# Stick-breaking attention pipeline: value product spread over four steps per head-pair group, with new value and output lags

A Trainium2 kernel in raw Bass, reviewed for correctness before it was run.

## The reference

~~~python
import jax, jax.numpy as jnp
from jax import lax
import numpy as np
D_MODEL = 1024
BATCH = 1
SEQ = 1024
DEPTH = 1
MEM_LEN = 256
D_MIX = D_MODEL
SB_HEAD_DIM = 64
SB_WIDTH = D_MIX // 2
SB_HEADS = SB_WIDTH // SB_HEAD_DIM
POOL_WIDTH = D_MIX - SB_WIDTH
POOL_WINDOWS = (2, 4, 8, 16)
POOL_GROUPS = len(POOL_WINDOWS)
POOL_GROUP_DIM = POOL_WIDTH // POOL_GROUPS
IN_COLS = 3 * SB_WIDTH + POOL_WIDTH
Q_BLOCK = 128
MEM_HEADS = 4
MEM_HEAD_DIM = D_MODEL // MEM_HEADS
D_FF = 256 * ((8 * D_MODEL // 3 + 255) // 256)
FFN_RESIDUAL_WEIGHT = 0.5
EPS = 1e-6
kernel_name = "hybrid_stickbreaking_pool_macaron_layer"
def rmsnorm(x, g):
    xf = x.astype(jnp.float32)
    xf = xf * lax.rsqrt(jnp.mean(xf * xf, axis=-1, keepdims=True) + EPS)
    return xf.astype(x.dtype) * g
def swiglu(h, w_gate, w_up, w_down):
    return (jax.nn.silu(h @ w_gate) * (h @ w_up)) @ w_down
def stick_breaking_attention(q, k, v):
    S = q.shape[2]
    scale = q.shape[-1] ** -0.5
    outs = []
    for i in range(S // Q_BLOCK):
        q0 = i * Q_BLOCK
        kv_len = q0 + Q_BLOCK
        q_blk = q[:, :, q0:kv_len]
        k_pre = k[:, :, :kv_len]
        v_pre = v[:, :, :kv_len]
        z = jnp.einsum("bhqd,bhkd->bhqk", q_blk, k_pre).astype(jnp.float32) * scale
        q_pos = q0 + jnp.arange(Q_BLOCK)
        k_pos = jnp.arange(kv_len)
        strict = k_pos[None, :] < q_pos[:, None]
        log_rest = jnp.where(strict, jax.nn.log_sigmoid(-z), 0.0)
        suffix = lax.cumsum(log_rest, axis=3, reverse=True) - log_rest
        a = jnp.where(strict, jnp.exp(jax.nn.log_sigmoid(z) + suffix), 0.0)
        outs.append(jnp.einsum("bhqk,bhkd->bhqd", a.astype(v.dtype), v_pre))
    return jnp.concatenate(outs, axis=2)
def causal_multiscale_pool(u):
    B, S, _ = u.shape
    uf = u.astype(jnp.float32).reshape(B, S, POOL_GROUPS, POOL_GROUP_DIM)
    cs = jnp.concatenate([jnp.zeros_like(uf[:, :1]), jnp.cumsum(uf, axis=1)], axis=1)
    pos = jnp.arange(S)
    pooled = []
    for g, w in enumerate(POOL_WINDOWS):
        hi = cs[:, 1:, g]
        lo = cs[:, jnp.maximum(pos + 1 - w, 0), g]
        count = jnp.minimum(pos + 1, w).astype(jnp.float32)
        pooled.append((hi - lo) / count[None, :, None])
    pooled = jnp.stack(pooled, axis=2)
    return (pooled - uf).astype(u.dtype)
def memory_cross_attention(h, mem_n, w_q, w_kv, w_o):
    B, S, _ = h.shape
    M = mem_n.shape[1]
    q = (h @ w_q).reshape(B, S, MEM_HEADS, MEM_HEAD_DIM)
    kv = (mem_n @ w_kv).reshape(B, M, 2, MEM_HEADS, MEM_HEAD_DIM)
    k, v = kv[:, :, 0], kv[:, :, 1]
    s = jnp.einsum("bshd,bmhd->bhsm", q, k).astype(jnp.float32) * (MEM_HEAD_DIM ** -0.5)
    p = jax.nn.softmax(s, axis=-1).astype(v.dtype)
    o = jnp.einsum("bhsm,bmhd->bshd", p, v).reshape(B, S, D_MODEL)
    return o @ w_o
def parallel_head_group_mixer(h, w_in, w_pool, pool_scale, w_out):
    B, S, _ = h.shape
    proj = h @ w_in
    q, k, v, u = jnp.split(proj, [SB_WIDTH, 2 * SB_WIDTH, 3 * SB_WIDTH], axis=-1)
    to_heads = lambda t: t.reshape(B, S, SB_HEADS, SB_HEAD_DIM).transpose(0, 2, 1, 3)
    o_sb = stick_breaking_attention(to_heads(q), to_heads(k), to_heads(v))
    o_sb = o_sb.transpose(0, 2, 1, 3).reshape(B, S, SB_WIDTH)
    pooled = causal_multiscale_pool(u)
    o_pool = jnp.einsum("bsgc,gcd->bsgd", pooled, w_pool).reshape(B, S, POOL_WIDTH) * pool_scale
    return jnp.concatenate([o_sb, o_pool], axis=-1) @ w_out
def setup_inputs(seed: int = 0) -> dict:
    key = jax.random.key(seed)
    ks = jax.random.split(key, 24)
    def dense(k, shape, fan_in):
        return jax.random.normal(k, shape, jnp.float32) * fan_in ** -0.5
    def gain(k, shape):
        return 1.0 + 0.02 * jax.random.normal(k, shape, jnp.float32)
    L, D = DEPTH, D_MODEL
    return {
        "x": jax.random.normal(ks[0], (BATCH, SEQ, D), jnp.float32),
        "mem": jax.random.normal(ks[1], (BATCH, MEM_LEN, D), jnp.float32),
        "ffn1_norm": gain(ks[2], (L, D)),
        "ffn1_w_gate": dense(ks[3], (L, D, D_FF), D),
        "ffn1_w_up": dense(ks[4], (L, D, D_FF), D),
        "ffn1_w_down": dense(ks[5], (L, D_FF, D), D_FF),
        "mix_norm": gain(ks[6], (L, D)),
        "w_in": dense(ks[7], (L, D, IN_COLS), D),
        "w_pool": dense(ks[8], (L, POOL_GROUPS, POOL_GROUP_DIM, POOL_GROUP_DIM), POOL_GROUP_DIM),
        "pool_scale": gain(ks[9], (L, POOL_WIDTH)),
        "w_out": dense(ks[10], (L, D_MIX, D), D_MIX),
        "mem_q_norm": gain(ks[11], (L, D)),
        "mem_kv_norm": gain(ks[12], (L, D)),
        "mem_w_q": dense(ks[13], (L, D, D), D),
        "mem_w_kv": dense(ks[14], (L, D, 2 * D), D),
        "mem_w_o": dense(ks[15], (L, D, D), D),
        "ffn2_norm": gain(ks[16], (L, D)),
        "ffn2_w_gate": dense(ks[17], (L, D, D_FF), D),
        "ffn2_w_up": dense(ks[18], (L, D, D_FF), D),
        "ffn2_w_down": dense(ks[19], (L, D_FF, D), D_FF),
        "final_norm": gain(ks[20], (D,)),
    }
def reference(x, mem, ffn1_norm, ffn1_w_gate, ffn1_w_up, ffn1_w_down, mix_norm, w_in, w_pool,
              pool_scale, w_out, mem_q_norm, mem_kv_norm, mem_w_q, mem_w_kv, mem_w_o,
              ffn2_norm, ffn2_w_gate, ffn2_w_up, ffn2_w_down, final_norm):
    for l in range(DEPTH):
        x = x + FFN_RESIDUAL_WEIGHT * swiglu(rmsnorm(x, ffn1_norm[l]), ffn1_w_gate[l], ffn1_w_up[l], ffn1_w_down[l])
        x = x + parallel_head_group_mixer(rmsnorm(x, mix_norm[l]), w_in[l], w_pool[l], pool_scale[l], w_out[l])
        x = x + memory_cross_attention(rmsnorm(x, mem_q_norm[l]), rmsnorm(mem, mem_kv_norm[l]),
                                       mem_w_q[l], mem_w_kv[l], mem_w_o[l])
        x = x + FFN_RESIDUAL_WEIGHT * swiglu(rmsnorm(x, ffn2_norm[l]), ffn2_w_gate[l], ffn2_w_up[l], ffn2_w_down[l])
    return rmsnorm(x, final_norm)
_drawn_inputs = setup_inputs
def setup_inputs(seed=0):
    import zlib
    import numpy as np
    out = dict(_drawn_inputs(seed))
    spreads = {}
    factors = {'ffn1_norm': 6.43,
     'mix_norm': 4.202,
     'pool_scale': 5.936,
     'mem_q_norm': 8.0,
     'mem_kv_norm': 8.0,
     'ffn2_norm': 22.798,
     'final_norm': 8.691}
    for name, (base, spread) in spreads.items():
        noise = np.random.default_rng([zlib.crc32(name.encode()), seed]).standard_normal(out[name].shape)
        drawn = base * np.exp(spread * noise) if base else spread * noise
        out[name] = __import__('jax').numpy.asarray(drawn.astype(out[name].dtype))
    for name, factor in factors.items():
        out[name] = (out[name] * factor).astype(out[name].dtype)
    return out
~~~

## The kernel before

This version passed the check below.

Parts that the change does not touch are left out, as marked.

~~~python
from contextlib import ExitStack
import concourse.bass as bass
from concourse import mybir
ALU = mybir.AluOpType
ACT = mybir.ActivationFunctionType
F32 = mybir.dt.float32
F32R = mybir.dt.float32r
AX_X = mybir.AxisListType.X
P = 128
HALF = 512
EPS = 1e-6
POOL_WINDOWS = (2, 4, 8, 16)
PAD = max(POOL_WINDOWS)
def layer_program(nc, x, mem, ffn1_norm, ffn1_w_gate, ffn1_w_up, ffn1_w_down, mix_norm, w_in, w_pool,
                  pool_scale, w_out, mem_q_norm, mem_kv_norm, mem_w_q, mem_w_kv, mem_w_o,
                  ffn2_norm, ffn2_w_gate, ffn2_w_up, ffn2_w_down, final_norm, out):
    _, SEQ, D = x.shape
    MEM = mem.shape[1]
    F = ffn1_w_gate.shape[2]
    DC = D // P
    TC = SEQ // P
    HT = HALF // P
    FC = F // P
    PAIRS = FC // 2
    MC = MEM // P
    SBW = D // 2
    HEADS = SBW // 64
    SB_SCALE = 64 ** -0.5
    MHEADS = 4
    HD = D // MHEADS // P
    MEM_SCALE = (D // MHEADS) ** -0.5
    NG = len(POOL_WINDOWS)
    PAIR_ORDER = (0, 3, 1, 2)
    AT_BLOCKS = 24
    AT_FIRST = {0: 16, 3: 0, 1: 16, 2: 0}
    assert D == 1024 and SEQ == 2 * HALF and PAIRS == 11 and MC == 2
    ctx = ExitStack()
    with ctx:
        def sb(name, shape, dt=F32, into=ctx):
            return into.enter_context(nc.sbuf_tensor(name, shape, dt))
        def sem(name):
            return ctx.enter_context(nc.semaphore(name))
        ARENA = 220
# ... lines 44 to 60 left out
        QC = DC // 2
# ... lines 62 to 64 left out
        ORDER = (1, 6, 7, 2, 5, 4, 3)
# ... lines 66 to 156 left out
        PLACES = len(pool_hi)
# ... lines 158 to 160 left out
        BETAS = 5
# ... lines 162 to 174 left out
        q_spill_hi = nc.dram_tensor("q_spill_hi", [SBW, SEQ], F32).ap()
        q_spill_lo = nc.dram_tensor("q_spill_lo", [SBW, SEQ], F32).ap()
        k_spill_hi = nc.dram_tensor("k_spill_hi", [SBW, SEQ], F32).ap()
        k_spill_lo = nc.dram_tensor("k_spill_lo", [SBW, SEQ], F32).ap()
        h_spill = nc.dram_tensor("h_spill", [2, F, HALF], F32).ap()
        ps = ctx.enter_context(nc.psum_tensor("ps", [P, 8, HALF], F32))
# ... lines 181 to 198 left out
        BLOCKS = ("A11", "B11", "A21", "A22", "B12", "B22", "A12", "B21")
# ... lines 200 to 202 left out
        GATE_W, UP_W, DOWN_W = ((ffn1_w_gate[0], ffn2_w_gate[0]), (ffn1_w_up[0], ffn2_w_up[0]),
                                (ffn1_w_down[0], ffn2_w_down[0]))
        NM = 2 * PAIRS
        MATS = NM - 2
        def nth_product(r, m, p):
            return 7 * (MATS * r + m - 2) + ORDER.index(p) + 1
        SUMS = (5, 6, 7, 3)
# ... lines 210 to 219 left out
        QUARTERS = ("c11", "c21", "c12", "c22")
        HOME = {"c11": "c11", "c21": "s6", "c12": "s1", "c22": "s7"}
# ... lines 222 to 230 left out
        NTH = {0: 0, 2: 1, 3: 2, 4: 3, 5: 4, 6: 5}
        TMADE, TSPLIT = ("T1", "T3", "T2", "T4"), ("T2", "T1", "T3", "T4")
        C_SLOT = {(0, 0, 0): 1, (0, 0, 1): 6, (0, 1, 0): 7, (0, 1, 1): 2,
                  (1, 0, 0): 5, (1, 0, 1): 4, (1, 1, 0): 3, (1, 1, 1): 8}
        C_BANK = {(0, 0, 0): 0, (0, 0, 1): 2, (1, 0, 0): 1, (1, 0, 1): 3,
# ... lines 236 to 240 left out
        STEPS = 7 * PAIRS
        PRODUCTS = (1, 5, 6, 3, 7, 2, 4)
        USES = {1: ("A11", "B11", "A21"), 5: ("A21", "A22", "B12", "B11"), 6: ("A22", "A11", "B22", "B11"),
                3: ("A12", "A21", "B22"), 7: ("A11", "B22", "B12"), 2: ("A12", "B21"), 4: ("A22", "B21")}
        INTO = {1: (0, 1), 5: (1, 0), 6: (0, 0), 3: (0, 0), 7: (1, 0), 2: (0, 1), 4: (1, 1)}
        OPENS = (1, 5, 2)
        KH = (5, 6)
# ... lines 248 to 268 left out
        MADE = len(made_at)
# ... lines 270 to 301 left out
        TILE_ORDER = {12: (1, 0, 2, 3)}
# ... lines 303 to 306 left out
        ADDS_ALL = adds_before[14]
# ... lines 308 to 351 left out
        Y_BANK = (0, 2, 4, 6, 0, 2, 4, 6)
        BC_BANK = (6, 7, 6, 3, 2, 3, 2, 7)
        TOT_BANK = {2: 0, 3: 1, 4: 0, 5: 1, 6: 0, 7: 1}
        X_BY_ACT, X_BANKS = (6, 7, 4, 5), (1, 3, 4, 5)
        SQ_ORDER = {3: (5, 4, 6, 7, 0, 1, 2, 3)}
# ... lines 357 to 371 left out
        POOL_FIRST, POOL_AMONG = 4, ((0, 1), (1, 2), (2, 3), (3, 4))
        wi = w_in[0]
        A_TILES = [("q", 0), ("k", 0), ("u", 0), ("q", 1), ("u", 1), ("k", 1), ("u", 2), ("q", 2), ("u", 3),
# ... lines 375 to 385 left out
        for n, (kind, j) in enumerate(A_TILES):
# ... lines 387 to 392 left out
            else:
                a_work += [("unit", n, half, k + half) for half in range(2)]
                parts = range(2)
            a_units += [(kind, j, part) for part in parts]
            a_empty += [("unit", k + part) for part in parts]
            a_done.append(len(a_units) if parts else None)
            if n + 2 < len(A_TILES):
# ... lines 400 to 404 left out
        A_PROJ = len(a_units)
# ... lines 406 to 412 left out
            slot = 1 - slot if kind in ("q", "k") else slot
        a_bank, a_after, a_hi_of, ring, holds = [], [], [], 0, {}
        for k, (kind, j, part) in enumerate(a_units):
            if kind == "v":
                bank = (part + 4) % TC
            else:
                bank, ring = 4 + ring, (ring + 1) % 4
            a_after.append(holds.get(bank, 0))
            holds[bank] = k + 1
            if bank < 4:
                z_banks_free = k + 1
            a_bank.append(bank)
            a_hi_of.append(sum(u[0] not in ("u", "v") for u in a_units[:k]))
        mem_k, mem_v = mem_w_kv[0][:, 0:D], mem_w_kv[0][:, D:2 * D]
        b_source = {"out0": w_out[0], "out1": w_out[0], "mk": mem_k, "q0": mem_w_q[0], "q1": mem_w_q[0],
                    "o0": mem_w_o[0], "o1": mem_w_o[0]}
        def tiles(kind, lo, hi):
            return [("tile", kind, j) for j in range(lo, hi)]
        def xn_steps(q, lo, hi):
            return [("xn", q, c) for c in range(lo, hi)]
        B_STEPS = tiles("out0", 0, 1) + [("mem_rms",)] + tiles("out0", 1, 3) + [("memT",)] + tiles("out0", 3, DC)
        for j in range(0, DC, 2):
            B_STEPS += tiles("mk", j, j + 1) + [("tot", 4)] * (j == 0) + tiles("mk", j + 1, j + 2)
            B_STEPS += tiles("out1", j, j + 1) + [("bc", 4)] * (j == 0)
            B_STEPS += tiles("mv", j, j + 2) + xn_steps(4, j, j + 1)
            B_STEPS += tiles("out1", j + 1, j + 2) + xn_steps(4, j + 1, j + 2)
        B_STEPS += tiles("q0", 0, 1) + [("tot", 5)] + tiles("q0", 1, 2) + [("bc", 5)]
        for j in range(2, DC):
            B_STEPS += xn_steps(5, *((2 * j - 4, 2 * j - 2) if j < 4 else (j, j + 1))) + tiles("q0", j, j + 1)
        for h in range(MHEADS):
            B_STEPS += [("S", 0, h)] + tiles("q1", HD * h, HD * h + 1) + [("T", 0, h)]
            B_STEPS += tiles("q1", HD * h + 1, HD * (h + 1)) + [("PV", 0, h)]
        for h in range(MHEADS):
            B_STEPS += [("S", 1, h)] + tiles("o0", HD * h, HD * h + 1) + [("T", 1, h)]
            B_STEPS += tiles("o0", HD * h + 1, HD * (h + 1)) + [("PV", 1, h)]
        B_STEPS += tiles("o1", 0, 1) + [("tot", 6)] + tiles("o1", 1, 2) + [("bc", 6)]
        for j in range(2, DC - 2):
            B_STEPS += xn_steps(6, 2 * j - 4, 2 * j - 2) + tiles("o1", j, j + 1)
        B_STEPS += [("ffn",)] + tiles("o1", DC - 2, DC)
        B_TILES = [step for step in B_STEPS if step[0] == "tile"]
        b_tile = {step: n for n, step in enumerate(B_TILES)}
        ADDS = ("out0", "out1", "o0", "o1")
        b_first, b_hi_of, n_units, n_hi = {}, {}, 0, 0
        for step in B_STEPS:
            b_first[step] = n_units
            made = {"PV": HD, "tile": 1}.get(step[0], 0)
            if step[:2] == ("tile", "mv"):
                made = MC * (step[2] % 2)
            for k in range(n_units, n_units + made):
                b_hi_of[k] = n_hi
                n_hi += step[0] == "PV" or step[1] not in ADDS
            n_units += made
        def pv_step(w):
            return ("PV", w // MHEADS, w % MHEADS)
        M = HEADS * TC
        W = M // 4
        def tile_at(m):
            return 2 * (m // (2 * TC)) + m // 2 % 2, 2 * PAIR_ORDER[m // 4 % (TC // 2)] + m % 2
        def group_at(w):
            return w // (TC // 2), PAIR_ORDER[w % (TC // 2)]
        turns_before = [0]
        for m in range(M):
            turns_before.append(turns_before[-1] + tile_at(m)[1] // 4 + 1)
        z_bank, z_free_after = [], []
        holds = {}
        for m in range(M):
            i, first = tile_at(m)[1], (z_bank[-1][1] % 4 if m else 0)
            z_bank.append((first, first + i // 4 + 1))
            z_free_after.append(max([holds.get(b, -1) + 1 for b in range(*z_bank[m])]))
            holds.update((b, m) for b in range(*z_bank[m]))
        assert all(end <= 4 for _, end in z_bank)
        def long_tiles(m):
            return sum(tile_at(k)[1] >= 4 for k in range(m + 1))
        STILL_BANK = a_bank[A_PROJ + 4]
        TURN_BANKS = [b for b in (4, 5, 6) if b != STILL_BANK]
        assert STILL_BANK != 7
        def turns(m):
            i = tile_at(m)[1]
            return [(turns_before[m] + n, TURN_BANKS[(turns_before[m] + n) % 2], 4 * n, min(4 * n + 4, i + 1))
                    for n in range(i // 4 + 1)]
        turn_of = [(m, first) for m in range(M) for _, _, first, _ in turns(m)]
        def by_dve(m, first):
            return tile_at(m)[1] >= 4 and first == 0
        def turned(nth):
            m, first = turn_of[nth]
            return (s_aT_dve, long_tiles(m)) if by_dve(m, first) else (s_aT, m + 1)
        def aT_part(buf, m, lo_, hi_):
            h, i = tile_at(m)
            first = AT_FIRST[i // 2] + h % 2 * (i // 2 * 2 + 2)
            return buf[:, first + lo_:first + hi_, (m % 2) * P:(m % 2 + 1) * P]
        STICK_LAG, TURN_LAG, VALUE_LAG, OUT_LAG = 1, 4, 9, 11
        def next_splits(m, p):
            if m == NM - 1:
                return ()
            return (p,)
        EARLY = {5: 0, 4: 1, 3: 2}
        def adds_behind(r, e):
            g = max([g for g in range(13) if last_of[g] + (3 if g == 11 else 4) <= e], default=None)
            if g is None:
                return []
            n = e - last_of[g] - (3 if g == 11 else 4)
            at_once = 4 if g == 11 or (r == 1 and g == 12) else 2
            return [(g, *a) for a in ADDS_2[g][at_once * n:at_once * (n + 1)]]
        block = ctx.enter_context(nc.Block())
        @block.sync
        def _(sp):
            def x_load(t):
                sp.dma_start(x_rows[:, t, :], x[0, t * P:(t + 1) * P, :]).then_inc(s_x_in[t], 16)
            for t in range(HT):
                x_load(t)
            def raw_half(r, m, i):
                src = (GATE_W, UP_W)[m % 2][r]
                sp.dma_start(raw_in[m % 2][:, i], cols(src, m // 2 + PAIRS * i)).then_inc(p1_in[m % 2], 16)
            def raw_load(r, m):
                for i in range(2):
                    raw_half(r, m, i)
            def store(r, t, k):
                n = QUARTERS.index(k)
                half, f = n // 2, t + PAIRS * (n % 2)
                sp.wait_ge(p1_h, nth_quarter(r, t, k))
                sp.dma_start(h_spill[half, f * P:(f + 1) * P, :],
                             made_in[1][HOME[k]][:]).then_inc(p1_store[n], 16)
            def piece_load(r, name, kh, first, end):
                a, b = int(name[1]) - 1, int(name[2]) - 1
                k = first + (6 if kh and first < 5 else 0)
                f = k + PAIRS * (b if name[0] == "A" else a)
                rows = slice(f * P, (f + end - first) * P)
                src = (DOWN_W[r][rows, a * HALF:(a + 1) * HALF] if name[0] == "A" else h_spill[1 - b, rows, :])
                sp.dma_start(piece[name][:, first:end, :],
                             src.rearrange("(k p) n -> p k n", p=P)).then_inc(p2_in[name][first // 2], 16)
            def whole(r, name):
                for first, end in ((0, 2), (2, 4), (4, 5)):
                    piece_load(r, name, 0, first, end)
            def ffn_loads(r):
                sp.wait_ge(c_wlo, 8 * r + 4)
                raw_load(r, 2)
                store(r, 0, "c11")
                store(r, 0, "c21")
                sp.wait_ge(t_tlo, 16 * (r + 1))
                raw_load(r, 3)
                store(r, 0, "c12")
                store(r, 0, "c22")
                for t in range(1, PAIRS):
                    for m in (2 * t, 2 * t + 1):
                        if m + 2 < NM:
                            sp.wait_ge(p1_wlo, 7 * (MATS * r + m - 1))
                            raw_load(r, m + 2)
                    if t < PAIRS - 1:
                        for k in QUARTERS:
                            store(r, t, k)
                for done in p1_store:
                    sp.wait_ge(done, 16 * (PAIRS * r + KH[0]))
                last = NM - 1
                sp.wait_ge(p1_done, nth_product(r, last, 1))
                whole(r, "A11")
                sp.wait_ge(p1_done, nth_product(r, last, 6))
                whole(r, "B11")
                sp.wait_ge(p1_done, nth_product(r, last, 7))
                whole(r, "A21")
                store(r, PAIRS - 1, "c11")
                sp.wait_ge(p1_done, nth_product(r, last, 2))
                whole(r, "A22")
                sp.wait_ge(p1_done, nth_product(r, last, 5))
                whole(r, "B12")
                whole(r, "B22")
                store(r, PAIRS - 1, "c21")
                whole(r, "A12")
                for k in ("c12", "c22"):
                    store(r, PAIRS - 1, k)
                whole(r, "B21")
                for done in p1_store:
                    sp.wait_ge(done, 16 * PAIRS * (r + 1))
                for e in range(7 * KH[0]):
                    for name in BLOCKS:
                        used = [g for g in range(7) if name in USES[PRODUCTS[g]]]
                        slot = e - first_of[used[-1]]
                        if e == last_of[used[0]]:
                            sp.wait_ge(p2_lo, 2 * (STEPS * r + e + 1))
                            piece_load(r, name, 1, 5, 6)
                        if slot in (1, 3):
                            sp.wait_ge(p2_lo, 2 * (STEPS * r + e + 1))
# ... lines 594 to 777 left out
        def _(pe):
# ... lines 779 to 970 left out
                if t in (6, 7):
                    pe.wait_ge(s_y, t - 3)
                for c in range(DC):
                    mm = pe.transpose(ps[:, Y_BANK[t] + c // 4, (c % 4) * P:(c % 4 + 1) * P],
                                      xT[:, c, t * P:(t + 1) * P], ident[:])
                mm.then_inc(s_yT, 1)
            pe.wait_ge(s_gains, 1)
            ffn(0)
            def a_emptied(k):
                if a_after[k]:
                    pe.wait_ge(a_free, a_after[k])
            for step in a_work:
                if step[0] == "pair":
                    _, half, k = step
                    if half == 0:
                        pe.wait_ge(p2_add, max(added(0, 12, 3), added(0, 12, 0)))
                    pair([(ps[:, a_bank[k + n], :], lambda d, n=n: wa_hi[:, n, d, :],
                           lambda d, n=n: wa_lo[:, n, d, :], a_out, half) for n in range(2)],
                         [(a_lo, 1), (a_lo, 2)], 2 + half, DC if half == 0 else DC // 2,
                         {4: [lambda: norm_tot(3)], 6: [lambda: norm_bc(3)]} if half == 0 else {})
                elif step[0] == "unit":
                    _, n, half, k = step
                    pe.wait_ge(a_lo, n + 1)
                    a_emptied(k)
                    for d in range(DC):
                        mm = three(ps[:, a_bank[k], :], wa_hi[:, n % 2, d, :], wa_lo[:, n % 2, d, :],
                                   a_hi_t[half][:, d, :], a_lo_t[half][:, d, :], d == 0, d == DC - 1)
                    mm.then_inc(a_out, 1)
                else:
                    _, n, k = step
                    j = A_TILES[n][1]
                    pe.wait_ge(a_lo, n + 1)
                    for t in range(TC):
                        if j == 0:
                            a_emptied(k + t)
                        for e in range(2):
                            d = 2 * j + e
                            tt = slice(t % HT * P, (t % HT + 1) * P)
                            mm = three(ps[:, a_bank[k + t], :], a_hi_t[t // HT][:, d, tt], a_lo_t[t // HT][:, d, tt],
                                       v_wide(wa_hi, n % 2)[:, e], v_wide(wa_lo, n % 2)[:, e],
                                       d == 0, d == DC - 1)
                        if j == 3:
                            mm.then_inc(a_out, 1)
                    if j < 3:
                        mm.then_inc(a_half, 1)
            pe.wait_ge(s_wp, 1)
            def pool_map(k):
                _, g, half = a_units[k]
                a_emptied(k)
                pe.wait_ge(s_pl, k - A_PROJ + 1)
                three(ps[:, a_bank[k], :], wp_hi[:, g, :], wp_lo[:, g, :],
                      pool_hi[(k - A_PROJ) % PLACES], pool_lo[(k - A_PROJ) % PLACES], True, True).then_inc(a_out, 1)
            for k in pool_first:
                pool_map(k)
            def scores(m):
                h, i = tile_at(m)
                slot, g = (h // 2 + 1) % 2, h % 2
                if m % (2 * TC) in (0, 2):
                    pe.wait_ge(s_stack[slot][g], 96 * (h // 4 + 1))
                queries = q_stack[slot][:, g, i * P:(i + 1) * P]
                if z_free_after[m]:
                    pe.wait_ge(s_sig, 2 * z_free_after[m])
                n = (i + 1) * P
                for lo in range(0, n, HALF):
                    keys = slice(lo, min(n, lo + HALF))
                    z = ps[:, z_bank[m][0] + lo // HALF, 0:keys.stop - lo]
                    pe.matmul(z, queries, k_lo2[slot][:, g, keys], start=True, stop=False)
                    if keys.stop == n:
                        pe.matmul(ps[:, z_bank[m][0] + lo // HALF, i * P - lo:n - lo], ident_r, neg,
                                  start=False, stop=False)
                    mm = pe.matmul(z, queries, k_hi2[slot][:, g, keys], start=False, stop=True)
                mm.then_inc(s_z, 1)
            def turn(m):
                pe.wait_ge(s_a, m + 1)
                for nth, bank, first, end in turns(m):
                    if nth >= 2:
                        pe.wait_ge(*turned(nth - 2))
                    for j in range(first, end):
                        mm = pe.transpose(ps[:, bank, (j - first) * P:(j - first + 1) * P],
                                          beta[m % BETAS][:, j * P:(j + 1) * P], ident[:])
                    mm.then_inc(s_aT_ps, 1)
            def values(w, part):
                hp, b = group_at(w)
                if part == 0:
                    pe.wait_ge(s_aT, 4 * w + 4)
                    if b >= 2:
                        pe.wait_ge(s_aT_dve, long_tiles(4 * w + 3))
                    if w:
                        pe.wait_ge(s_o_free, w)
                n = 2 * b + 2
                for j in range(part * n // 2, (part + 1) * n // 2):
                    lo = P if j == n - 1 else 0
                    for g in range(2):
                        o = ps[64 * g:64 * (g + 1), 7, (w % 2) * 2 * P:(w % 2 + 1) * 2 * P]
                        mm = pe.matmul(o[:, lo:], v_all[:, j, hp * P + 64 * g:hp * P + 64 * (g + 1)],
                                       aT[:, AT_FIRST[b] + g * n + j, lo:], start=j == 0, stop=j == n - 1)
                if part:
                    mm.then_inc(s_o, 1)
            def tile(step):
                k = b_first[step]
                _, kind, j = step
                n = b_tile[step]
                pe.wait_ge(b_lo, n + 1)
                if kind == "mk" and j == 0:
                    pe.wait_ge(s_memT, DC)
                if kind == "o0" and j == 0:
                    pe.wait_ge(b_free, b_first[pv_step(MHEADS - 1)] + HD)
                if kind == "o1" and j == 0:
                    pe.wait_ge(b_free, b_first[pv_step(2 * MHEADS - 1)] + HD)
                if kind == "mv":
                    for t in range(MC):
                        if j % 2 == 0:
                            pe.wait_ge(b_free, k + t - 3)
                        for e in range(DC // 2):
                            d = DC // 2 * (j % 2) + e
                            tt = slice(t * P, (t + 1) * P)
                            mm = three(ps[:, 4 + (k + t) % 4, 0:2 * P], memT_hi[:, d, tt], memT_lo[:, d, tt],
                                       wide(wb_hi, n % 2)[:, e], wide(wb_lo, n % 2)[:, e],
                                       d == 0, d == DC - 1)
                        if j % 2:
                            mm.then_inc(b_out, 1)
                    if j % 2 == 0:
                        mm.then_inc(b_half, 1)
                    return
                if k >= 4:
                    pe.wait_ge(b_free, k - 3)
                bank = ps[:, 4 + k % 4, :]
                order = [*range(DC // 2, DC), *range(DC // 2)] if kind == "out0" else range(DC)
                for d in order:
                    ends = d == order[0], d == order[-1]
                    if n < 2 and d == DC // 2 - 1:
                        pe.wait_ge(s_o_free, W - 1 + n)
                    if kind == "mk":
                        mm = three(bank[:, 0:MEM], wb_hi[:, n % 2, d, :], wb_lo[:, n % 2, d, :],
                                   memT_hi[:, d, :], memT_lo[:, d, :], *ends)
                        continue
                    half = int(kind[-1])
                    if kind in ("q0", "q1") and j == 0:
                        pe.wait_ge(s_xn, DC * NTH[4 + half] + d + 1)
                    mm = three(bank, wb_hi[:, n % 2, d, :], wb_lo[:, n % 2, d, :],
                               a_hi_t[half][:, d, :], a_lo_t[half][:, d, :], *ends)
                mm.then_inc(b_out, 1)
            pe.wait_ge(a_free, z_banks_free)
            pe.wait_ge(s_neg, 2)
            pe.wait_ge(s_ident_r, 1)
            for s in range(M + OUT_LAG):
                if s < M:
                    scores(s)
                if s < len(pool_among):
                    for k in pool_among[s]:
                        pool_map(k)
                if s == TURN_LAG:
                    pe.wait_ge(a_free, len(a_units))
                if 0 <= s - TURN_LAG < M:
                    turn(s - TURN_LAG)
                if s == M + 4:
                    pe.wait_ge(s_scan, M)
                    tile(B_STEPS[0])
                if VALUE_LAG <= s < M + VALUE_LAG and (s - VALUE_LAG) % 4 < 2:
                    values(*divmod(s - VALUE_LAG, 4))
            pe.wait_ge(s_aT, M)
            pe.wait_ge(s_aT_dve, long_tiles(M - 1))
            pe.wait_ge(s_o_free, W - 4)
            for step in B_STEPS:
                k = b_first[step]
                if step[0] == "tile":
                    if step != B_STEPS[0]:
                        tile(step)
                elif step[0] == "memT":
                    pe.wait_ge(s_mem_scaled, MC)
                    for c in range(DC):
                        for t in range(MC):
                            mm = pe.transpose(ps[:, c // 2, c % 2 * MEM + t * P:c % 2 * MEM + (t + 1) * P],
                                              mem_rows[:, t, c * P:(c + 1) * P], ident[:])
                        mm.then_inc(s_memT_ps, 1)
                elif step[0] == "tot":
                    if step[1] == 4:
                        pe.wait_ge(s_memT_tmp, DC)
                    norm_tot(step[1])
                elif step[0] == "bc":
                    norm_bc(step[1])
                elif step[0] == "S":
                    _, half, h = step
                    w = half * MHEADS + h
                    pe.wait_ge(b_free, b_first[("tile", f"q{half}", HD * (h + 1) - 1)] + 1)
                    if w >= 1:
                        pe.wait_ge(s_exp, HT * w)
                    for t in range(HT):
                        tt = slice(t * P, (t + 1) * P)
                        for e in range(HD):
                            c = HD * h + e
                            mm = three(ps[:, t // 2, (t % 2) * MEM:(t % 2 + 1) * MEM],
                                       mq_hi[:, c, tt], mq_lo[:, c, tt], mk_hi[:, c, :], mk_lo[:, c, :],
                                       e == 0, e == HD - 1)
                    mm.then_inc(s_S, 1)
                elif step[0] == "T":
                    _, half, h = step
                    w = half * MHEADS + h
                    pe.wait_ge(s_prob, w + 1)
                    if w >= 1:
                        pe.wait_ge(s_pT, w)
                    for m in range(MC):
                        for t in range(HT):
                            mm = pe.transpose(ps[:, 2 + m, t * P:(t + 1) * P],
                                              prob[:, w % 2, t, m * P:(m + 1) * P], ident[:])
                    mm.then_inc(s_pT_ps, 1)
                elif step[0] == "PV":
                    _, half, h = step
                    w = half * MHEADS + h
                    pe.wait_ge(s_pT, w + 1)
                    for e in range(HD):
                        pe.wait_ge(b_free, k - 3)
                        ch = slice((HD * h + e) * P, (HD * h + e + 1) * P)
                        for m in range(MC):
                            mm = three(ps[:, 4 + k % 4, :], mv_hi[:, m, ch], mv_lo[:, m, ch],
                                       pT_hi[:, m, :], pT_lo[:, m, :], m == 0, m == MC - 1)
                        mm.then_inc(b_out, 1)
                        k += 1
            ffn(1)
            for t in range(HT, TC):
                y_turn(t)
        @block.scalar
        def _(act):
            def copy(to, src, scale=1.0):
                return act.activation(to, src, ACT.Copy, scale=scale)
            def square(q, c):
                nth = DC * (q - 2) + c
                if nth >= 2:
                    act.wait_ge(s_ssq, nth - 1)
                chunk = SQ_ORDER[q][c] if q in SQ_ORDER else c
                act.activation(squares[q // 4][:, nth % 2], xT[:, chunk, tok(q % 2)], ACT.Square).then_inc(s_sq, 1)
            def norm_std(q):
                act.wait_ge(s_var, q + 1)
                act.activation(std[:, q, :], var[:, q, :], ACT.Sqrt).then_inc(s_std, 1)
            def xn_hi(q, c):
                act.wait_ge(s_xn_tmp, DC * NTH[q] + c + 1)
                if q in (0, 6):
                    copy(t_hi["B11" if c < QC else "B21"][:, c % QC, :], b_keep[0][:, c, :]).then_inc(s_xn_hi, 1)
                else:
                    copy(a_hi_t[q % 2][:, c, :], xn_tmp[:, c % 2]).then_inc(s_xn_hi, 1)
            def weight_hi(r, m, p):
                if p in (1, 2, 4):
                    act.wait_ge(p1_in[m % 2], 32 * (PAIRS * r + m // 2 + 1))
                    src = wide_block(raw_block(m, p))
                else:
                    act.wait_ge(p1_sum, nth_sum(r, m, p))
                    src = st_at(m, p)
                if m > 2:
                    act.wait_ge(p1_done, nth_product(r, m - 1, p))
# ... lines 1220 to 1404 left out
            def empty(step):
# ... lines 1406 to 1412 left out
                k = step[1]
                kind, j, part = a_units[k]
                bank = ps[:, a_bank[k], :]
                if k == A_PROJ - 2:
# ... lines 1417 to 1420 left out
                if kind == "pool":
                    copy(a_hi_t[part][:, DC // 2 + j, :], bank,
                         scale=gains[:, GP + j:GP + j + 1]).then_inc(a_ehi, 1)
                    if k - A_PROJ + PLACES < 2 * NG:
# ... lines 1425 to 1438 left out
            def b_weight(n):
# ... lines 1440 to 1446 left out
                copy(wb_hi[:, n % 2], wb_raw[:, n % 2]).then_inc(b_hi, 1)
            for s in range(M + OUT_LAG):
                if s < M:
                    n = (tile_at(s)[1] + 1) * P
# ... lines 1451 to 1460 left out
                if s < len(pool_among):
                    for k in pool_among[s]:
                        empty(("unit", k))
                m = s - TURN_LAG
                if m == 0:
                    for slot in range(2):
                        act.wait_ge(s_spill[slot], 32 * (2 * SBW // P))
                if 0 <= m < M:
                    for nth, bank, first, end in turns(m):
# ... lines 1470 to 1474 left out
                        copy(aT_part(aT, m, first, end),
                             ps[:, bank, 0:(end - first) * P].rearrange("p (j t) -> p j t", t=P)).then_inc(s_aT, 1)
                if s >= OUT_LAG and (s - OUT_LAG) % 4 == 0:
                    w = (s - OUT_LAG) // 4
                    hp, b = group_at(w)
                    act.wait_ge(s_o, w + 1)
# ... lines 1481 to 1575 left out
        def _(dve):
# ... lines 1577 to 1876 left out
            def empty(step):
# ... lines 1878 to 1882 left out
                elif step[0] == "unit":
                    k = step[1]
                    kind, j, part = a_units[k]
                    bank = ps[:, a_bank[k], :]
                    if k == A_PROJ - 2:
                        for part_ in range(PLACES):
                            pool_lo_part(part_)
                    if kind == "u":
                        dve.wait_ge(a_out, k + 1)
                        if j:
                            dve.wait_ge(s_pooled, j)
                        dve.tensor_copy(u[:, PAD + part * HALF:PAD + (part + 1) * HALF], bank
                                        ).then_inc(a_free, 1)
                    elif kind == "v":
                        dve.wait_ge(a_out, k + 1)
                        dve.tensor_copy(v_all[:, part, :], bank).then_inc(a_free, 1)
                    else:
                        dve.wait_ge(a_ehi, a_hi_of[k] + 1)
                    if kind == "pool":
                        to = a_lo_t[part][:, DC // 2 + j, :]
                        dve.scalar_tensor_tensor(out=to, in0=bank, scalar=gains[:, GP + j:GP + j + 1],
                                                 in1=plain(a_hi_t[part][:, DC // 2 + j, :]), op0=ALU.mult,
                                                 op1=ALU.subtract).then_inc(a_free, 1)
                        if k - A_PROJ + PLACES < 2 * NG:
# ... lines 1907 to 1938 left out
            def stick(m):
# ... lines 1940 to 1942 left out
                dve.tensor_tensor_scan(r[:, ::-1], r[:, ::-1], ps[:, STILL_BANK, 0:1].broadcast_to([P, n]), 1.0,
                                       ALU.mult, ALU.bypass).then_inc(s_scan, 1)
            for s in range(M + OUT_LAG):
                if 0 <= s - STICK_LAG < M:
                    stick(s - STICK_LAG)
                if s < len(pool_among):
                    for k in pool_among[s]:
                        empty(("unit", k))
                m = s - TURN_LAG
                if m == 0:
                    for slot in range(2):
                        dve.wait_ge(s_spill[slot], 32 * (2 * SBW // P))
                if 0 <= m < M:
                    for nth, bank, first, end in turns(m):
# ... lines 1957 to 1961 left out
                        dve.tensor_copy(aT_part(aT, m, first, end),
                                        ps[:, bank, 0:(end - first) * P].rearrange("p (j t) -> p j t", t=P)
                                        ).then_inc(s_aT_dve, 1)
                if s > OUT_LAG and (s - OUT_LAG - 1) % 4 == 0:
                    w = (s - OUT_LAG - 1) // 4
                    hp, b = group_at(w)
                    cols_ = slice(b % 2 * 2 * P, (b % 2 + 1) * 2 * P)
# ... lines 1969 to 2078 left out
_INS = ["x", "mem", "ffn1_norm", "ffn1_w_gate", "ffn1_w_up", "ffn1_w_down", "mix_norm", "w_in", "w_pool",
        "pool_scale", "w_out", "mem_q_norm", "mem_kv_norm", "mem_w_q", "mem_w_kv", "mem_w_o",
        "ffn2_norm", "ffn2_w_gate", "ffn2_w_up", "ffn2_w_down", "final_norm"]
def kernel(**inputs):
# ... lines 2083 to 2087 left out
    for name in _INS:
        a = np.ascontiguousarray(inputs[name])
        arrays[f"in_{name}"] = a
        args.append(nc.dram_tensor(f"in_{name}", a.shape, mybir.dt.from_np(a.dtype), kind="ExternalInput").ap())
    shape = arrays["in_x"].shape
    args.append(nc.dram_tensor("out_y", shape, F32, kind="ExternalOutput").ap())
# ... lines 2094 to 2097 left out
~~~

## The change

The stick-breaking phase is a software pipeline in which each step issues scores, transposes of the weights, and part of the value product. The change cuts each group's value matmuls into four parts, one per step, where two steps used to carry halves and two carried none. This evens out TensorE work between score tiles. `VALUE_LAG` becomes 8 so that the first part follows directly after the group's last transpose. `OUT_LAG` becomes 12 so that the output is drained once the fourth part is done.

~~~diff
--- before.py
+++ after.py
@@ -499,9 +499,9 @@
         def aT_part(buf, m, lo_, hi_):
             h, i = tile_at(m)
             first = AT_FIRST[i // 2] + h % 2 * (i // 2 * 2 + 2)
             return buf[:, first + lo_:first + hi_, (m % 2) * P:(m % 2 + 1) * P]
-        STICK_LAG, TURN_LAG, VALUE_LAG, OUT_LAG = 1, 4, 9, 11
+        STICK_LAG, TURN_LAG, VALUE_LAG, OUT_LAG = 1, 4, 8, 12
         def next_splits(m, p):
             if m == NM - 1:
                 return ()
             return (p,)
@@ -1057,15 +1057,15 @@
                         pe.wait_ge(s_aT_dve, long_tiles(4 * w + 3))
                     if w:
                         pe.wait_ge(s_o_free, w)
                 n = 2 * b + 2
-                for j in range(part * n // 2, (part + 1) * n // 2):
+                for j in range(part * n // 4, (part + 1) * n // 4):
                     lo = P if j == n - 1 else 0
                     for g in range(2):
                         o = ps[64 * g:64 * (g + 1), 7, (w % 2) * 2 * P:(w % 2 + 1) * 2 * P]
                         mm = pe.matmul(o[:, lo:], v_all[:, j, hp * P + 64 * g:hp * P + 64 * (g + 1)],
                                        aT[:, AT_FIRST[b] + g * n + j, lo:], start=j == 0, stop=j == n - 1)
-                if part:
+                if part == 3:
                     mm.then_inc(s_o, 1)
             def tile(step):
                 k = b_first[step]
                 _, kind, j = step
@@ -1125,9 +1125,9 @@
                     turn(s - TURN_LAG)
                 if s == M + 4:
                     pe.wait_ge(s_scan, M)
                     tile(B_STEPS[0])
-                if VALUE_LAG <= s < M + VALUE_LAG and (s - VALUE_LAG) % 4 < 2:
+                if VALUE_LAG <= s < M + VALUE_LAG:
                     values(*divmod(s - VALUE_LAG, 4))
             pe.wait_ge(s_aT, M)
             pe.wait_ge(s_aT_dve, long_tiles(M - 1))
             pe.wait_ge(s_o_free, W - 4)
~~~

## The check

The check is the build for the chip, then a run in the instruction-level simulator with its race detector on. The run must end, and the outputs must be finite and agree with the reference within bounds. The ways it can end:

A. it passes
B. a data race: two accesses to the same memory (SBUF, PSUM or DRAM) that nothing orders, a PSUM bank conflict among them
C. a semaphore race: a wait that different increments can meet, or an increment or clear that is not ordered with a wait and can change what the wait sees
D. deadlock or hang: instructions wait on each other for ever, whether the build finds the cycle, the simulator stops, or the run times out
E. NaN or inf turns up in an output or on the way
F. wrong values: finite, but they differ from the reference by more than the check allows
G. a read of memory that was never written or still holds another tile's data, or an access out of bounds
H. the build refuses the kernel: no space, an operand or instruction that the hardware rules do not allow, or a check of the builder such as low-precision accumulation
I. the chip stops the program with an error

## The review, before the run

**Sizes.** M = 64 tiles and W = 16 groups. Group w covers tiles 4w to 4w+3. Within a step TensorE runs scores(s), turn(s-4), then values. VectorE runs stick(s-1), its `aT` copies for m = s-4, then its output step.

**Splitting (safe).** `range(part * n // 4, (part + 1) * n // 4)` covers 0..n-1 exactly once for n = 2, 4, 6, 8. For n = 2, parts 0 and 2 are empty and part 3 holds j = 1, so `mm` is defined at `if part == 3`. `s_o` still rises once per group. Only j = 0 starts an accumulation, and the two g halves lie in different quadrants of bank 7.

**`aT` ready (safe).** values(w,0) at step 8+4w waits `s_aT >= 4w+4`. The last turn needed was issued at step 4w+7.

**`aT` reuse (safe).** Group w+2 overwrites group w's region from tile 4w+8, whose turn is at TensorE step 4w+12. values(w,3) is at 4w+11. The copies must wait for that transpose, and the Trainium skill's page "TensorE: Matmul & The Clock Gate" says matmuls complete in program order. The later ACT `s_o` wait therefore opens no race.

**Betas, z banks, tail (safe).** turn and scores keep their steps. The loop runs to s = 75, and the last VectorE output is at s = 73. `tile(B_STEPS[0])` at s = 68 needs `s_o_free >= 15`. The VectorE output for w = 14 is at s = 69, with no turn left to wait for.

**Bank 7 handshake (least trusted).** values(w,0) executes `pe.wait_ge(s_o_free, w)`, so group w-1 must be drained first. The increment of `s_o_free` is in omitted lines. The out0 tiles wait on it before reading attention chunks of both `a_hi_t` and `a_lo_t`. Elsewhere VectorE forms the low part from PSUM and then frees the bank. VectorE's output step is therefore almost certainly the one that increments it.

That step runs at `s > OUT_LAG and (s - OUT_LAG - 1) % 4 == 0`.
- Before: group w-1 is drained at VectorE step 8+4w, and TensorE waits at step 9+4w. VectorE needs turns only up to tile 4w+4, which TensorE issued at step 8+4w.
- After: group w-1 is drained at VectorE step 9+4w, and TensorE waits at step 8+4w. Before that drain, VectorE step 9+4w copies `aT` for tile 4w+5. Its turn is at TensorE step 9+4w, behind the blocked wait.

The copy falls to VectorE when `tile_at(m)[1] >= 4 and first == 0`. That holds when group w+1 is odd, because `PAIR_ORDER = (0, 3, 1, 2)`.

- w = 1: TensorE at step 12 needs `s_o_free >= 1`, from VectorE step 13. There m = 9 has i = 3, so VectorE makes no copy. ACT's share at step 12 needs turn(8), already issued, and values(0,3), issued at step 11. This trip passes.
- w = 2: TensorE at step 16 needs `s_o_free >= 2`, from VectorE step 17. There m = 13 has i = 5, so VectorE copies its first four blocks. The turns before it number 4 + 8 + 4 + 2 = 18, so that copy needs `s_aT_ps >= 19`. TensorE has issued only turn(12) and leaves the count at 18. turn(13) is at TensorE step 17.

TensorE waits for VectorE's drain of group 1, and VectorE waits for TensorE's transpose of tile 13. Each is earlier in its own queue than what the other needs, so neither moves. If ACT alone incremented `s_o_free`, at step 8+4w, the cycle would not exist. The low-part reads argue against that.

**Numerics.** The order of accumulation over j is unchanged, so no value moves.

Chances: A 6%, B 2%, C 1%, D 88%, E 0.5%, F 1%, G 0.5%, H 0.5%, I 0.5%.

Forecast: D

## The result

The version deadlocked.

~~~text
DeadlockException: Deadlock detected!
simulate(): machine quiescent with 19 timeline(s) still parked — deadlock:
  core 0 I-1417: parked on SemWait { wait: SyncWait { sync_type: semaphore, id: 207, ant_name: Some("s_sig"), wait_mode: sem_ge_imm, wait_value: Some(36), wait_reg: None }, receive_overhead_ns: 8 }
  core 0 I-14365: parked on SemWait { wait: SyncWait { sync_type: semaphore, id: 206, ant_name: Some("s_z"), wait_mode: sem_ge_imm, wait_value: Some(18), wait_reg: None }, receive_overhead_ns: 4 }
  core 0 I-18325: parked on SemWait { wait: SyncWait { sync_type: semaphore, id: 212, ant_name: Some("s_aT_ps"), wait_mode: sem_ge_imm, wait_value: Some(19), wait_reg: None }, receive_overhead_ns: 11 }
  core 0 I-447: parked on SemWait { wait: SyncWait { sync_type: semaphore, id: 206, ant_name: Some("s_z"), wait_mode: sem_ge_imm, wait_value: Some(32), wait_reg: None }, receive_overhead_ns: 0 }
  core 0 I-6493: parked on DeviceAcquire { device: Engine { engine: PE, component: WAIT_STAGE }, role: OTHER, parts: DeviceParts { mask: 65535, mode: 0 } }
  core 0 I-6493: parked on SemWait { wait: SyncWait { sync_type: semaphore, id: 217, ant_name: Some("s_o_free"), wait_mode: sem_ge_imm, wait_value: Some(2), wait_reg: None }, receive_overhead_ns: 29 }
  core 0 I-6494: parked on DeviceAcquire { device: Engine { engine: PE, component: WAIT_STAGE }, role: OTHER, parts: DeviceParts { mask: 65535, mode: 0 } }
  core 0 I-6496: parked on DeviceAcquire { device: Engine { engine: PE, component: WAIT_STAGE }, role: OTHER, parts: DeviceParts { mask: 65535, mode: 0 } }
  core 0 I-6497: parked on DeviceAcquire { device: Engine { engine: PE, component: WAIT_STAGE }, role: OTHER, parts: DeviceParts { mask: 65535, mode: 0 } }
  core 0 I-6498: parked on DeviceAcquire { device: Engine { engine: PE, component: WAIT_STAGE }, role: OTHER, parts: DeviceParts { mask: 65535, mode: 0 } }
  core 0 I-6500: parked on DeviceAcquire { device: Engine { engine: PE, component: WAIT_STAGE }, role: OTHER, parts: DeviceParts { mask: 65535, mode: 0 } }
  Core 0: DVE waits for PE, PE waits for DVE.
  Core 0: DVE is stuck at I-18325 (EventSemaphore, just before kernel.py:1962): s_aT_ps (Sem212) is 18 and must be >= 19. PE I-6504 (Matmult, kernel.py:1049) would add 1, but comes 9 instructions after I-6493, where PE is stuck; 77 more instructions would add to it.
  Core 0: PE is stuck at I-6493 (Matmult, kernel.py:1065): s_o_free (Sem217) is 1 and must be >= 2. DVE I-18328 (TensorTensor, kernel.py:1578) would add 1, but comes 2 instructions after I-18325, where DVE is stuck; 14 more instructions would add to it.
[cut]
~~~

## Why

The two lag constants cause the fault together: `STICK_LAG, TURN_LAG, VALUE_LAG, OUT_LAG = 1, 4, 8, 12`. TensorE now asks for a drained bank 7 one step earlier, and VectorE drains it one step later.

On TensorE, `values(w, 0)` runs at step 8 + 4w and first executes `pe.wait_ge(s_o_free, w)`. On VectorE, the output step runs when `(s - OUT_LAG - 1) % 4 == 0`. Group w-1 is therefore drained at step 13 + 4(w-1) = 9 + 4w. Within that step the `aT` copy for tile m = s - 4 = 4w + 5 stands ahead of the drain. TensorE issues that tile's transpose in its own step 9 + 4w, behind the wait it has not passed.

The copy is VectorE's only when `tile_at(m)[1] >= 4 and first == 0`.

- **w = 1:** tile 9 has i = 3, so VectorE copies nothing and the drain happens. `s_o_free` reaches 1.
- **w = 2:** tile 13 has i = 5, so VectorE copies its first four blocks. Tiles 0 to 12 make 4 + 8 + 4 + 2 = 18 turns, so the copy needs 19.

In TensorE's order at the stop, `values(2, 0)` at step 16 (kernel.py:1065) comes before the transposes of tile 13 at step 17 (kernel.py:1049). In VectorE's order, the copy for tile 13 at step 17 (kernel.py:1962) comes before the drain of group 1 in the same step. TensorE therefore waits for VectorE's drain, and VectorE waits for TensorE's transpose.

The message gives the same numbers: "s_aT_ps (Sem212) is 18 and must be >= 19" and "s_o_free (Sem217) is 1 and must be >= 2". The counts also close. For `s_aT_ps`, 18 + 1 + 77 = 96, which is 24 turns per 16 tiles over 64 tiles. For `s_o_free`, 1 + 1 + 14 = 16 = W, one per group, and the instruction named as adding the next one is a DVE TensorTensor.

The parked waits on `s_z >= 18` and `s_sig >= 36` look like followers. scores(16) is the last issued before the stall, which leaves `s_z` at 17.

No repair is shown. The smallest one supported is `OUT_LAG = 11` with the rest of the change kept (not run). VectorE then drains group w-1 at step 8 + 4w, behind the copy for tile 4w + 4. TensorE issues that tile's transpose at step 8 + 4w ahead of `values(w, 0)`, because `turn` precedes `values` in the step. ScalarE's `act.wait_ge(s_o, w + 1)` at step 11 + 4w is met by `values(w, 3)` in TensorE's step 11 + 4w, which itself holds no `s_o_free` wait. This would remove the cycle itself, not silence the check.

Restoring `VALUE_LAG = 9` while keeping 12 would also break this cycle (not run). It moves `values(w, 3)` to step 12 + 4w, behind `turn(4w + 8)`. That tile's copies go to group w's `aT` region; for w = 3, tile 20's copy writes block 4, which `values(3, 3)` also reads, so waiting for that tile's transpose would no longer protect the read by itself.

The quarter split, `if part == 3` and the dropped `% 4 < 2` have no part in the cycle. Each j is visited once and `s_o` still rises once per group.

The evidence does not settle what the omitted ScalarE and VectorE lines wait on. It therefore does not show that the repaired version passes the rest of the check.

## On a chip

The kernel would hang on a chip as well: each engine waits for a semaphore count that the other reaches at an instruction behind its own wait. This rests on the two waits in the code and on the Trainium skill's page "TensorE: Matmul & The Clock Gate", which says matmuls stay in program order and VectorE's queue is strict FIFO. No chip run is shown.

## The review in hindsight

The review named the cause, the trip and both counts before the run. The deciding step was to place TensorE's wait and VectorE's drain of group w-1 on one step scale: "After: group w-1 is drained at VectorE step 9+4w, and TensorE waits at step 8+4w." It then looked for what stands ahead of the drain in VectorE's own step.

It did not stop at the first trip. It found that w = 1 passes because tile 9 gives VectorE no copy, and that w = 2 fails at `s_aT_ps >= 19` with 18 issued. The run stopped at that place with those values.

The main inference was that VectorE raises `s_o_free`, since that line is left out; the `s_aT_ps` wait in front of VectorE's copy is left out too. The review marked it as such and said that a ScalarE increment would remove the cycle. The message settles it by naming DVE as the engine that would add the next increment. No real flaw shows in the argument.

## What to carry to other kernels

When the lags of a software pipeline change, write for every handshake the step of the wait and the step of the release. Then list what the releasing engine must pass earlier in its own queue. If any of that needs an instruction which the waiting engine issues after its wait, the two lock. Check trips in which the work divides differently between engines, since the first trip may pass: here w = 1 passed and w = 2 stopped.
